# A change to a kernel

A Trainium2 kernel in raw Bass. Each change is traced through the code before it is run; then its result is given, and at the end why.

## The inputs

From the reference program:

~~~python
D_MODEL = 1024
BATCH = 1
SEQ = 128
DEPTH = 1
DEC_BATCH = 1
DEC_SEQ = 256
PAST_LEN = 128
GRID_W = 64
POOL_WIDTH = 512
POOL_GROUPS = 4
POOL_GROUP_DIM = POOL_WIDTH // POOL_GROUPS
POOL_WINDOWS = (2, 4, 8, 16)
MLSTM_HEADS = 4
MLSTM_HEAD_DIM = 128
MLSTM_WIDTH = MLSTM_HEADS * MLSTM_HEAD_DIM
MIX_WIDTH = POOL_WIDTH + MLSTM_WIDTH
N_DIR = 2
GATE_COLS = N_DIR * 2 * MLSTM_HEADS
IN_COLS = POOL_WIDTH + 4 * MLSTM_WIDTH + GATE_COLS
CHUNK = 64
N_EXPERTS = 64
TOP_K = 6
N_EXPERT_GROUPS = 8
TOPK_GROUPS = 4
EXPERT_DIM = 256
SHARED_DIM = 256
ROUTED_SCALE = 2.5
N_MOD = 6
EPS = 1e-6
kernel_name = "hybrid_pool_mlstm_moe_flow_step"
_drawn_inputs = setup_inputs
def setup_inputs(seed: int = 0) -> dict:
    key = jax.random.key(seed)
    ks = jax.random.split(key, 26)
    D = D_MODEL
    H, Dh = MLSTM_HEADS, MLSTM_HEAD_DIM
    def nrm(k, shape, s):
        return jax.random.normal(k, shape, jnp.float32) * s
    def gain(k):
        return 1.0 + nrm(k, (DEPTH, D), 0.05)
    b_i = nrm(ks[0], (DEPTH, N_DIR, 1, H), 0.1)
    b_f = 3.0 + 3.0 * jax.random.uniform(ks[1], (DEPTH, N_DIR, 1, H), jnp.float32)
    return {
        "x_prompt": nrm(ks[2], (BATCH, SEQ, D), 1.0),
        "x_sample": nrm(ks[3], (DEC_BATCH, DEC_SEQ, D), 1.0),
        "state_C": nrm(ks[4], (DEC_BATCH, DEPTH, N_DIR, H, Dh, Dh), 0.3),
        "state_n": nrm(ks[5], (DEC_BATCH, DEPTH, N_DIR, H, Dh), 0.3),
        "state_m": nrm(ks[6], (DEC_BATCH, DEPTH, N_DIR, H), 1.0),
        "c": nrm(ks[7], (DEC_BATCH, D), 1.0),
        "c_ctx": nrm(ks[8], (D,), 1.0),
        "w_ada": nrm(ks[9], (DEPTH, D, N_MOD * D), 0.5 * D ** -0.5),
        "b_ada": nrm(ks[10], (DEPTH, N_MOD * D), 0.1),
        "g_pre_mix": gain(ks[11]),
        "w_in": nrm(ks[12], (DEPTH, D, IN_COLS), D ** -0.5),
        "b_gate": jnp.concatenate([b_i, b_f], axis=2),
        "w_pool": nrm(ks[13], (DEPTH, POOL_GROUPS, POOL_GROUP_DIM, POOL_GROUP_DIM), POOL_GROUP_DIM ** -0.5),
        "pool_scale": 1.0 + nrm(ks[14], (DEPTH, POOL_WIDTH), 0.1),
        "w_out": nrm(ks[15], (DEPTH, MIX_WIDTH, D), MIX_WIDTH ** -0.5),
        "g_post_mix": gain(ks[16]),
        "g_pre_ffn": gain(ks[17]),
        "w_router": nrm(ks[18], (DEPTH, D, N_EXPERTS), D ** -0.5),
        "b_router": nrm(ks[19], (DEPTH, N_EXPERTS), 0.01),
        "w_expert_gu": nrm(ks[20], (DEPTH, N_EXPERTS, D, 2 * EXPERT_DIM), D ** -0.5),
        "w_expert_down": nrm(ks[21], (DEPTH, N_EXPERTS, EXPERT_DIM, D), EXPERT_DIM ** -0.5),
        "w_shared_gu": nrm(ks[22], (DEPTH, D, 2 * SHARED_DIM), D ** -0.5),
        "w_shared_down": nrm(ks[23], (DEPTH, SHARED_DIM, D), SHARED_DIM ** -0.5),
        "g_post_ffn": gain(ks[24]),
    }
def setup_inputs(seed=0):
    import zlib
    import numpy as np
    out = dict(_drawn_inputs(seed))
    spreads = {}
    factors = {'g_post_ffn': 4.048}
    for name, (base, spread) in spreads.items():
        noise = np.random.default_rng([zlib.crc32(name.encode()), seed]).standard_normal(out[name].shape)
        drawn = base * np.exp(spread * noise) if base else spread * noise
        out[name] = __import__('jax').numpy.asarray(drawn.astype(out[name].dtype))
    for name, factor in factors.items():
        out[name] = (out[name] * factor).astype(out[name].dtype)
    return out
~~~

## The kernel

This version passes the check below. Parts that the changes do not touch are left out, as marked.

~~~python
from contextlib import ExitStack
import numpy as np
import concourse.bass as bass
from concourse import mybir
P = 128
D = 1024
NC = D // P
T_CTX, T_LAT = 128, 256
T = T_CTX + T_LAT
NT = T // P
GRID_W = 64
WINDOWS = (2, 4, 8, 16)
# ... lines 13 to 17 left out
NE = 64
# ... lines 19 to 28 left out
ROUNDS = T // CAP - 1
N_OVER = (T * TOPK) // (CAP + 1) + 1
N_OVER += N_OVER % 2
N_TAB = NE + N_OVER + 2
MAIN_PAIRS = NE // 2
OVER_PAIRS = N_OVER // 2
# ... lines 35 to 40 left out
AX = mybir.AxisListType
C_IDENT = 0
# ... lines 43 to 75 left out
    def __init__(self, engine, semaphore, count=0):
        self.engine, self.semaphore, self.count = engine, semaphore, count
    def add(self, instruction):
        instruction.then_inc(self.semaphore, 1)
        self.count = self.count + 1
    def wait(self):
        self.engine.wait_ge(self.semaphore, self.count)
    def link(self, instruction):
        self.add(instruction)
        self.wait()
def build_layer(nc, t_in, t_out):
    with ExitStack() as ctx:
        cursor = [(nc.sbuf_base + 31) // 32 * 32]
        def at(name, shape, offset, dt=F32):
            return nc.alloc_sbuf_tensor_at(name, shape, dt, offset=offset)
        def place(name, shape, dt=F32):
            n = int(np.prod(shape[1:])) * 4
            n = (n + 31) // 32 * 32
            o = cursor[0]
            cursor[0] += n
            return nc.alloc_sbuf_tensor_at(name, shape, dt, offset=o)
        def region(nbytes):
            o = cursor[0]
            cursor[0] += nbytes
            return o
        def sem(name):
            return ctx.enter_context(nc.semaphore(name))
        w_gu, w_dn, w_lo, tail = [], [], [], []
        for s in range(SLOTS):
            w_lo.append(at(f"w_lo{s}", [P, NC, 2 * F], cursor[0], F32R))
            w_gu.append(place(f"w_gu{s}", [P, NC, 2 * F]))
            tail.append(cursor[0])
            w_dn.append(place(f"w_dn{s}", [P, 2, D]))
        x = place("x", [P, NT, D])
        tT_lo = at("tT_lo", [P, NC, T], cursor[0], F32R)
        hT = place("hT", [P, NC, T])
        w_hi = [at(f"w_hi{k}", [P, NC // 2, MW], tail[k], F32R) for k in range(2)]
# ... lines 113 to 118 stand in the diff
        small = place("small", [P, 48])
        scT = place("scT", [P, NC, 32])
        table_e = place("table_e", [1, N_TAB + 2], I32)
        BC = region(24576)
        Z = region(49152)
        assert cursor[0] <= nc.sbuf_usable_end, (cursor[0], nc.sbuf_usable_end)
        ident = const[:, C_IDENT:C_IDENT + P]
        tri = const[:, C_TRI:C_TRI + P]
        ones = const[:, C_ONES:C_ONES + P]
        iota = const[:, C_IOTA:C_IOTA + NE]
        def mask(d):
            return const[:, C_MASK + d * P:C_MASK + (d + 1) * P]
        xn = at("xn", [P, NT, D], BC)
        g_in = at("g_in", [36, T], BC)
        g_lf = at("g_lf", [36, T], BC + 1536)
        g_t = at("g_t", [36, T], BC + 3072)
        g_b = at("g_b", [36, T], BC + 4608)
        g_u = at("g_u", [36, T], BC + 6144)
        g_mx = at("g_mx", [36, T], BC + 7680)
        em = [at("em0", [P, NT, P], BC), at("em1", [P, NT, P], BC + 9280)]
        nd = [at("nd0", [P, NT, DV], BC + 6144), at("nd1", [P, NT, DV], BC + 7712)]
        kw = [at("kw0", [P, DH], BC + 10816), at("kw1", [P, DH], BC + 11328)]
        wgp = at("wgp", [P, NC, 100], BC + 12288)
        wgs = at("wgs", [P, NC, 16], BC + 15488)
        e_t = [at("e0", [P, 4, P], BC + 15104), at("e1", [P, 4, P], BC + 17152)]
        p_t = [at("p0", [P, 4, P], BC + 19200), at("p1", [P, 4, P], BC + 21248)]
        dT = [at("dT0", [P, T], BC + 15104), at("dT1", [P, T], BC + 17152)]
        w_pool = at("w_pool", [P, len(WINDOWS), P], BC + 21248)
        g_nat = at("g_nat", [36, 3, T], BC + 15104)
        bc = at("bc", [P, 6, D], BC)
        hgT = at("hgT", [P, NC, P], BC)
        y_hi = at("y_hi", [P, D], BC + 4096, F32R)
        y_lo = at("y_lo", [P, D], BC + 8192, F32R)
        sil = at("sil", [P, F], BC + 12288)
# ... lines 153 to 163 stand in the diff
        hsum = at("hsum", [P, NT, MW], Z)
        o_tok = at("o_tok", [P, NT, MW], Z + 6144)
        qT = at("qT", [P, H, T], Z + 12288)
        kT = at("kT", [P, H, T], Z + 18432)
        v1 = at("v1", [P, NT, H, DV], Z + 24576)
        k_tok = at("k_tok", [P, MW], Z + 30784)
        poolm = at("poolm", [P, len(WINDOWS), T_CTX + 2 * T_LAT], Z + 32832)
        c0n = at("c0n", [P, 2 * H, DV], Z + 43072)
        gT = at("gT", [P, 3, NT, 2 * H], Z + 47200)
        emT = at("emT", [P, NT, 2 * H], Z + 47488)
        modT = at("modT", [P, 2, NC, 2], Z + 47584)
        h_hi = at("h_hi", [P, NT, NC, P], Z, F32R)
        h_lo = at("h_lo", [P, NT, NC, P], Z + 12288, F32R)
        junk = at("junk", [P, D], Z + 36864)
        tn = at("tn", [P, D], Z + 24576)
        hp = at("hp", [P, NC, P], Z + 28672)
        hg = at("hg", [P, 2, 512], Z + 32768)
        f_acc = at("f_acc", [P, NT, D], Z + 36864)
        R = Z + 32768
# ... lines 183 to 187 left out
        top2 = at("top2", [P, NT * NG, 8], Z + 24576)
        gext = at("gext", [P, NT, NG + 4], Z + 25344)
        gout = at("gout", [P, NT, NG + 4], Z + 25536)
        best = at("best", [P, NT, 8], Z + 25728)
        flags = at("flags", [NE, ROUNDS, NE], Z + 26112)
        index = at("index", [NE, ROUNDS, NE], Z + 27392)
        match = at("match", [NE, ROUNDS, NE], Z + 28672)
        match2 = at("match2", [NE, ROUNDS, NE], Z + 29952)
        items = at("items", [NE, 8], Z + 31232)
        diag_e = at("diag_e", [NE, NE], Z + 31264)
        diag_r = at("diag_r", [NE, NE], Z + 31520)
        sum_sq = small[:, 0:3]
        rstd = small[:, 3:6]
# ... lines 201 to 210 left out
        psum = ctx.enter_context(nc.psum_tensor("psum", [P, 8 * 512], F32))
        def bank(b, a=0, z=512):
            return psum[:, 512 * b + a:512 * b + z]
        x_in, ct_in, const_in = sem("x_in"), sem("ct_in"), sem("const_in")
        rows_in, gate_in, pool_in = sem("rows_in"), sem("gate_in"), sem("pool_in")
        state_in, router_in, grow2_in = sem("state_in"), sem("router_in"), sem("grow2_in")
        gu_in = [sem(f"gu_in{s}") for s in range(SLOTS)]
        dn_in = [sem(f"dn_in{s}") for s in range(SLOTS)]
        gu_used = [sem(f"gu_used{s}") for s in range(SLOTS)]
        dn_used = [sem(f"dn_used{s}") for s in range(SLOTS)]
        out_sem, m_out = sem("out_sem"), sem("m_out")
        dve_own, act_own = sem("dve_own"), sem("act_own")
        zeroed, sc_ready, sq_ready, xn_ready = sem("zeroed"), sem("sc_ready"), sem("sq_ready"), sem("xn_ready")
        xT_done, mod_ready, modT_done, modT_ready = (
            sem("xT_done"), sem("mod_ready"), sem("modT_done"), sem("modT_ready"))
        mod_a_ready, h1_act, h1_dve = sem("mod_a_ready"), sem("h1_act"), sem("h1_dve")
        wgp_ready, gates_done, gates_read, z_done, z_act, z_dve = (
            sem("wgp_ready"), sem("gates_done"), sem("gates_read"), sem("z_done"), sem("z_act"), sem("z_dve"))
        abs_ready, soft_ready, scans_ready, w_ready, nat_ready = (
            sem("abs_ready"), sem("soft_ready"), sem("scans_ready"), sem("w_ready"), sem("nat_ready"))
        gT_done, gT_ready, em_ready, ktok_done, ktok_ready = (
            sem("gT_done"), sem("gT_ready"), sem("em_ready"), sem("ktok_done"), sem("ktok_ready"))
        w_hi_ready, w_lo_ready, half_used = sem("w_hi_ready"), sem("w_lo_ready"), sem("half_used")
        th_ready, tl_ready, mhi_ready = sem("th_ready"), sem("tl_ready"), sem("mhi_ready")
        dT_done, dT_ready, yp_done, yp_ready = sem("dT_done"), sem("dT_ready"), sem("yp_done"), sem("yp_ready")
        st_done, nm_done, masked, e_ready, p_ready = (
            sem("st_done"), sem("nm_done"), sem("masked"), sem("e_ready"), sem("p_ready"))
        pv_read = sem("pv_read")
        pv_done, nd_ready, unit_ready, kw_ready, c_ready = (
            sem("pv_done"), sem("nd_ready"), sem("unit_ready"), sem("kw_ready"), sem("c_ready"))
        yml_ready, mT_done, mT_ready, bc_done, bc_ready, mods_final = (
            sem("yml_ready"), sem("mT_done"), sem("mT_ready"), sem("bc_done"), sem("bc_ready"), sem("mods_final"))
        wo_done, msq, tn_ready, x1_ready, xsq, hp_ready, hi_ready, lo_ready = (
            sem("wo_done"), sem("msq"), sem("tn_ready"), sem("x1_ready"), sem("xsq"), sem("hp_ready"),
            sem("hi_ready"), sem("lo_ready"))
        h2T_done, h2T_ready = sem("h2T_done"), sem("h2T_ready")
        logit_done, prob_ready, emask_ready, pos_done, item_ready, tab_done, tab_ready = (
            sem("logit_done"), sem("prob_ready"), sem("emask_ready"), sem("pos_done"), sem("item_ready"),
            sem("tab_done"), sem("tab_ready"))
        sh_gu_done = sem("sh_gu_done")
        silu_ready, a_ready, aT_done, actT_ready = (
# ... lines 252 to 258 stand in the diff
        w_in = t_in["w_in"][0].rearrange("(c p) n -> p c n", p=P)
        w_out = t_in["w_out"][0].rearrange("(c p) n -> p c n", p=P)
        w_sgu = t_in["w_shared_gu"][0].rearrange("(p c) n -> p c n", c=NC)
        w_sdn = t_in["w_shared_down"][0].rearrange("(p j) n -> p j n", j=2)
        w_egu = t_in["w_expert_gu"][0].rearrange("e (p c) n -> e p c n", c=NC)
        w_edn = t_in["w_expert_down"][0].rearrange("e (p j) n -> e p j n", j=2)
        COL = {"u": 0, "q": MW, "k": 2 * MW, "v": 3 * MW, "o": 4 * MW}
        order = ["a0", "a1", "a2", "a3", "q", "a4", "a5", "k", "a6", "a7", "v", "a8", "a9", "o", "u",
                 "w0", "w1", "a10", "a11", "s"]
        chunk = {name: i for i, name in enumerate(order)}
        PRE = len(order) // SLOTS
# ... lines 270 to 307 left out
        def low(engine, k):
# ... lines 309 to 312 left out
            engine.tensor_tensor(w_lo[s][:, cs, :], w_gu[s][:, cs, :], w_hi[half][:, :, :].bitcast(F32), ALU.subtract)\
# ... lines 314 to 350 left out
        def _(sp):
# ... lines 352 to 377 left out
            n_pairs = sp.value_load(table_e[0:1, N_TAB:N_TAB + 1], min_val=0, max_val=OVER_PAIRS)
            def over_pair(jj, q):
                for half in range(2):
                    s = 2 * q + half
                    e = sp.value_load(table_e[0:1, bass.ds(jj * 4 + (NE + s), 1)], min_val=0, max_val=NE - 1)
# ... lines 383 to 388 left out
            with sp.If(n_pairs > 0):
                over_pair(0, 0)
            with sp.Else():
                sp.nop()
            with sp.If(n_pairs > 1):
                over_pair(0, 1)
                with sp.Fori(1, OVER_PAIRS // 2) as jj:
                    for q in range(2):
                        with sp.If(jj * 2 + q < n_pairs):
                            over_pair(jj, q)
                        with sp.Else():
                            sp.nop()
            with sp.Else():
                sp.nop()
# ... lines 403 to 409 left out
        def _(a):
            own = Chain(a, act_own)
            a.wait_ge(zeroed, 1)
# ... lines 413 to 572 left out
            def sh_silu(i):
# ... lines 574 to 577 left out
                if i:
                    a.wait_ge(a_ready, i)
# ... lines 580 to 611 left out
            def hg_evac(p):
                for n in range(2):
                    a.wait_ge(gathered, p * 2 + (n + 1))
                    a.activation(hg[:, n, :], bank(n), ACT.Copy).then_inc(hg_ready, 1)
            def hgT_evac(p):
                for n in range(2):
                    a.wait_ge(hgT_done, p * 2 + (n + 1))
                    a.activation(hgT[:, 4 * n:4 * n + 4, :].rearrange("p c s -> p (c s)"), bank(n), ACT.Copy)\
                        .then_inc(hgT_ready, 1)
            def pair(it, q):
# ... lines 622 to 624 left out
                a.wait_ge(a_ready, p + NT)
# ... lines 626 to 633 left out
            with a.Fori(0, MAIN_PAIRS // 2) as it:
# ... lines 635 to 637 left out
            n_pairs = a.value_load(table_e[0:1, N_TAB:N_TAB + 1], min_val=0, max_val=OVER_PAIRS)
            with a.If(n_pairs > 0):
                pair(MAIN_PAIRS // 2, 0)
            with a.Else():
                a.nop()
            with a.If(n_pairs > 1):
                pair(MAIN_PAIRS // 2, 1)
                with a.Fori(1, OVER_PAIRS // 2) as jj:
                    for q in range(2):
                        with a.If(jj * 2 + q < n_pairs):
                            pair(jj + MAIN_PAIRS // 2, q)
                        with a.Else():
                            a.nop()
            with a.Else():
                a.nop()
            last = n_pairs * 6 + (6 * MAIN_PAIRS + 6)
            own.link(a.activation(sum_sq2[:, 0:1], eps, ACT.Sqrt))
            for i in range(NT):
                a.wait_ge(f_added, last + (2 * i + 2))
                own.link(a.activation(hp[:, :, :].rearrange("p c q -> p (c q)"), f_acc[:, i, :], ACT.Square, accum_out=sum_sq[:, i:i + 1]))
# ... lines 658 to 660 left out
        def _(v):
# ... lines 662 to 665 left out
            v.memset(eps, EPS).then_inc(zeroed, 1)
            own.add(v.memset(modrow[:, :, :], 0.0))
            v.memset(grow[:, :, :, :], 0.0).then_inc(zeroed, 1)
# ... lines 669 to 672 left out
            own.link(v.reciprocal(rstd, sum_sq))
            for i in range(NT):
                v.tensor_scalar(xn[:, i, :], x[:, i, :], rstd[:, i:i + 1], None, ALU.mult).then_inc(xn_ready, 1)
# ... lines 676 to 682 left out
            def one_plus(i, g):
                return v.scalar_tensor_tensor(modrow[:, i:i + 2, :], modrow[:, i:i + 2, :], 1.0, grow[:, g, :, :],
                                              ALU.add, ALU.mult)
# ... lines 686 to 697 left out
            for c in range(NC // 2):
                for m, (lo, hi) in enumerate(((0, T_CTX), (T_CTX, T))):
                    v.tensor_scalar(hT[:, c, lo:hi], psum[:, T * c + lo:T * c + hi], modT[:, 1, c, m:m + 1],
                                    modT[:, 0, c, m:m + 1], ALU.mult, ALU.add).then_inc(h1_dve, 1)
            low(v, 0)
            for half in range(2):
# ... lines 704 to 706 left out
                v.tensor_tensor(tT_lo[:, cs, :], hT[:, cs, :], tT_hi[half][:, :, :].bitcast(F32), ALU.subtract)\
# ... lines 708 to 717 left out
            v.scalar_tensor_tensor(g_t[:, :], g_lf[:, :], -1.0, g_lf[:, :], ALU.mult, ALU.max).then_inc(abs_ready, 1)
            own.link(v.tensor_scalar(g_lf[:, :], g_lf[:, :], 0.0, None, ALU.min))
            v.wait_ge(soft_ready, 1)
            own.link(v.tensor_tensor(g_lf[:, :], g_lf[:, :], g_t[:, :], ALU.subtract))
# ... lines 722 to 725 left out
            own.link(v.tensor_tensor(g_u[:, :], g_in[:, :], g_b[:, :], ALU.subtract))
# ... lines 727 to 729 left out
            own.add(v.tensor_scalar(g_lf[:, :], g_mx[:, :], -1.0, None, ALU.mult))
# ... lines 731 to 749 left out
            v.tensor_tensor(modrow[:, 4:6, :], modrow[:, 4:6, :], grow[:, 1, :, :], ALU.mult).then_inc(mods_final, 1)
            one_plus(8, 2).then_inc(mods_final, 1)
# ... lines 752 to 754 left out
            def outputs(n):
# ... lines 756 to 763 left out
                own.link(v.scalar_tensor_tensor(den, raw, -1.0, raw, ALU.mult, ALU.max))
                own.link(v.tensor_tensor(den, den, emT[:, :, row:row + 1].rearrange("p i o -> p (i o)"), ALU.max))
                own.link(v.reciprocal(rden, den))
                for i in range(NT):
                    dst = hsum[:, i, DH * h:DH * (h + 1)]
                    if d == 0:
                        ins = v.tensor_scalar(dst, t[:, i, 0:DH], rden[:, i:i + 1], None, ALU.mult)
                    else:
                        ins = v.scalar_tensor_tensor(dst, t[:, i, 0:DH], rden[:, i:i + 1], dst, ALU.mult, ALU.add)
# ... lines 773 to 785 left out
            def probabilities(n):
# ... lines 787 to 794 left out
                own.add(v.tensor_tensor(p_t[n % 2][:, 0:cut, :], e_t[n % 2][:, 0:cut, :],
                                        bank(sa, 0, P * cut).rearrange("p (b t) -> p b t", b=cut), ALU.mult))
                v.tensor_tensor(p_t[n % 2][:, cut:4, :], e_t[n % 2][:, cut:4, :],
                                rest.rearrange("p (b t) -> p b t", b=4 - cut), ALU.mult).then_inc(p_ready, 1)
# ... lines 799 to 808 left out
            for i in range(NT):
                v.tensor_tensor(hsum[:, i, :], hsum[:, i, :], o_tok[:, i, :], ALU.mult).then_inc(yml_ready, 1)
            for i in range(NT):
                v.wait_ge(mhi_ready, i + 1)
                v.tensor_tensor(tT_lo[:, 4:8, P * i:P * i + P], bank(6 + i % 2).rearrange("p (h t) -> p h t", h=H),
                                tT_hi[1][:, :, P * i:P * i + P].bitcast(F32), ALU.subtract).then_inc(mT_ready, 1)
            def bcast(k, i):
                return bc[:, k + 3 * (i > 0), :]
            def mix_normed(i):
                v.wait_ge(msq, i + 1)
                own.link(v.reciprocal(rstd[:, i:i + 1], sum_sq[:, i:i + 1]))
# ... lines 820 to 822 left out
                v.scalar_tensor_tensor(tn[:, :], bank(2 * i, 0, 1024), rstd[:, i:i + 1], bcast(0, i), ALU.mult, ALU.mult)\
                    .then_inc(tn_ready, 1)
            def modulated(i):
# ... lines 826 to 833 left out
                own.link(v.scalar_tensor_tensor(flat, x[:, i, :].rearrange("p (q c) -> p q c", c=NC), rstd2[:, i:i + 1],
                                                bcast(1, i).rearrange("p (q c) -> p q c", c=NC), ALU.mult, ALU.mult))
                v.tensor_tensor(flat, flat, bcast(2, i).rearrange("p (q c) -> p q c", c=NC), ALU.add).then_inc(hp_ready, 1)
            def residual(i):
                v.wait_ge(tn_ready, i + 1)
                v.tensor_tensor(x[:, i, :], x[:, i, :], tn[:, :], ALU.add).then_inc(x1_ready, 1)
            def low_part(i):
                v.wait_ge(hi_ready, i + 1)
                v.tensor_tensor(h_lo[:, i, :, :], hp[:, :, :], h_hi[:, i, :, :].bitcast(F32), ALU.subtract)\
# ... lines 843 to 858 left out
            def sh_a(i):
# ... lines 860 to 862 left out
                v.tensor_tensor(act[:, :, :].rearrange("s j q -> s q j"), sil[:, :].rearrange("s (q j) -> s q j", j=2),
                                bank(SH_BANK[i], F, 2 * F).rearrange("s (q j) -> s q j", j=2), ALU.mult)\
                    .then_inc(a_ready, 1)
# ... lines 866 to 887 left out
            own.link(v.tensor_scalar(gext[:, :, 0:NG], gsel, BIG, NEG, ALU.mult, ALU.add))
            for i in range(NT):
                own.add(v.tensor_tensor(ext[:, i, 0:NE].rearrange("p (g e) -> p g e", g=NG),
                                        biased[:, i, :].rearrange("p (g e) -> p g e", g=NG),
                                        gsel[:, i, :].unsqueeze(2).broadcast_to([P, NG, NE // NG]), ALU.mult))
# ... lines 893 to 905 left out
            v.tensor_scalar(emask[:, :, :], chosen[:, :, 0:NE], 3 * NEG, None, ALU.is_equal).then_inc(emask_ready, 1)
            v.wait_ge(emask_ready, 1)
            def f_first(i):
                if i == 0:
                    v.wait_ge(out_sem, 32)
                for n in range(2):
# ... lines 912 to 915 left out
                    v.tensor_copy(f_acc[:, i, 512 * n:512 * (n + 1)], bank(5 + n)).then_inc(f_added, 1)
            sh_a(1)
            v.wait_ge(grow2_in, 32)
            v.tensor_tensor(modrow[:, 10:12, :], modrow[:, 10:12, :], grow[:, 0, :, :], ALU.mult).then_inc(grow2_ready, 1)
            own.link(v.tensor_tensor(comb[:, :, :], s_prob[:, :, :], emask[:, :, :], ALU.mult))
            own.link(v.tensor_reduce(wsum, comb[:, :, :], AX.X, ALU.add))
            own.link(v.reciprocal(wsum, wsum))
            for i in range(NT):
                own.add(v.tensor_scalar(comb[:, i, :], comb[:, i, :], wsum[:, i:i + 1], ROUTED_SCALE, ALU.mult, ALU.mult))
            own.wait()
            own.link(v.tensor_copy(comb2[:, :, :, 0], comb[:, :, :]))
            own.link(v.tensor_tensor(comb2[:, :, :, 1], comb[:, :, :], comb2[:, :, :, 0].bitcast(F32), ALU.subtract))
            v.wait_ge(pos_done, 1)
            ranks = bank(3, 0, NT * NE).rearrange("p (i e) -> p i e", i=NT)
            own.link(v.scalar_tensor_tensor(posm[:, :, :], ranks, 1.0, emask[:, :, :], ALU.add, ALU.mult))
            own.link(v.tensor_scalar(posm[:, :, :], posm[:, :, :], -1.0, None, ALU.add))
            own.add(v.tensor_copy(table_e[0:1, 0:NE], const[0:1, C_IOTA:C_IOTA + NE]))
            own.add(v.memset(rank0[:, 0:NE], 0.0))
            own.wait()
            def make_onehot(p, par):
# ... lines 936 to 942 stand in the diff
                                              rank0[:, bass.ds(item, 1)], posm[:, i, bass.ds(e, 1)], ALU.add, ALU.is_equal)
# ... lines 944 to 960 stand in the diff
            own.wait()
            fl = flags[:, :, :].rearrange("p r e -> p (r e)")
            ix = index[:, :, :].rearrange("p r e -> p (r e)")
            own.link(v.tensor_tensor_scan(ix, fl, fl, 0.0, ALU.add, ALU.bypass))
            mt = match[:, :, :].rearrange("p r e -> p (r e)")
            own.link(v.scalar_tensor_tensor(mt, ix, const[0:NE, C_RANK:C_RANK + 1], fl, ALU.is_equal, ALU.mult))
            own.link(v.tensor_tensor(match2[:, :, :], match[:, :, :],
                                     const[0:NE, C_IOTA:C_IOTA + NE].unsqueeze(1).broadcast_to([NE, ROUNDS, NE]), ALU.mult))
            own.link(v.tensor_reduce(items[:, 0:1], match2[:, :, :].rearrange("p r e -> p (r e)"), AX.X, ALU.add))
            own.link(v.tensor_tensor(match2[:, :, :], match[:, :, :],
                                     const[0:NE, C_ROUND:C_END].unsqueeze(2).broadcast_to([NE, ROUNDS, NE]), ALU.mult))
            own.link(v.tensor_reduce(items[:, 1:2], match2[:, :, :].rearrange("p r e -> p (r e)"), AX.X, ALU.add))
            own.link(v.tensor_scalar(items[:, 1:2], items[:, 1:2], FAR, None, ALU.add))
            own.add(v.tensor_scalar(diag_e[:, :], ident[0:NE, 0:NE], items[:, 0:1], None, ALU.mult))
            v.tensor_scalar(diag_r[:, :], ident[0:NE, 0:NE], items[:, 1:2], None, ALU.mult).then_inc(item_ready, 1)
            v.wait_ge(tab_done, 1)
            own.add(v.tensor_copy(table_e[0:1, NE:N_TAB], bank(4, 0, N_TAB - NE)[0:1, :]))
            own.add(v.tensor_copy(rank0[:, NE:N_TAB], bank(4, NE, NE + N_TAB - NE)))
# ... lines 979 to 984 stand in the diff
            f_first(2)
            count0 = own.count
# ... lines 987 to 993 stand in the diff
                v.wait_ge(wsl_ready, p * 2 + 2)
# ... lines 995 to 1004 stand in the diff
            def f_add(p, parts=range(6)):
                for c in parts:
                    i, n = divmod(c, 2)
                    v.wait_ge(f_done, p * 6 + (5 + c + 1))
                    v.wait_ge(f_added, p * 6 + (c + 1))
                    dst = f_acc[:, i, 512 * n:512 * (n + 1)]
                    v.tensor_tensor(dst, dst, bank(5 + n), ALU.add).then_inc(f_added, 1)
            with v.Fori(0, MAIN_PAIRS // 2) as it:
                for q in range(2):
                    pair(it, q)
            n_pairs = v.value_load(table_e[0:1, N_TAB:N_TAB + 1], min_val=0, max_val=OVER_PAIRS)
            with v.If(n_pairs > 0):
                pair(MAIN_PAIRS // 2, 0)
            with v.Else():
                v.nop()
            with v.If(n_pairs > 1):
                pair(MAIN_PAIRS // 2, 1)
                with v.Fori(1, OVER_PAIRS // 2) as jj:
                    for q in range(2):
                        with v.If(jj * 2 + q < n_pairs):
                            pair(jj + MAIN_PAIRS // 2, q)
                        with v.Else():
                            v.nop()
            with v.Else():
                v.nop()
            own.count = n_pairs * STEPS + (count0 + STEPS * MAIN_PAIRS)
            last = n_pairs + MAIN_PAIRS
# ... lines 1032 to 1042 stand in the diff
            gated(0)
            f_add(last, range(2, 4))
            result(0)
            gated(1)
            f_add(last, range(4, 6))
            result(1)
            gated(2)
            result(2)
        @block.gpsimd
        def _(g):
            g.wait_ge(zeroed, 2)
            ada_rows = t_in["b_ada"][0].rearrange("(i j x) -> j i x", i=12, j=4)
# ... lines 1055 to 1061 left out
                for d in range(2):
                    g.dma_start(b_gate[32 * d:32 * d + H, :], t_in["b_gate"][0, d].rearrange("g h -> h g"))\
                        .then_inc(gate_in, 16)
                    g.dma_start(m0[32 * d:32 * d + H, :], t_in["state_m"][0, 0, d].rearrange("(h o) -> h o", o=1))\
                        .then_inc(gate_in, 16)
            g.wait_ge(w_lo_ready, 1)
            for k in range(1, 12):
                low(g, k)
            g.wait_ge(th_ready, 3)
            g.tensor_tensor(tT_lo[:, 0:4, :], hT[:, 0:4, :], tT_hi[0][:, :, :].bitcast(F32), ALU.subtract).then_inc(tl_ready, 1)
            low(g, 12)
            low(g, 13)
# ... lines 1074 to 1083 stand in the diff
                n = chunk[f"a{i}"]
                s = n % SLOTS
                if i == 0:
                    t.wait_ge(sc_ready, 1)
                t.wait_ge(gu_in[s], 16 * (n // SLOTS + 1))
                b = 6 + i % 2
                if i >= 4:
                    t.wait_ge(mod_ready, max(i - 1, 4))
                for c in range(NC):
                    for j in range(4):
                        ins = t.matmul(bank(b, P * (i % 4), P * (i % 4) + P)[32 * j:32 * j + 32, :],
                                       scT[:, c, :], w_gu[s][:, c, P * j:P * j + P],
# ... lines 1096 to 1100 left out
            for i in range(NT):
                t.wait_ge(xn_ready, i + 1)
                for c in range(NC):
                    ins = t.transpose(psum[:, T * c + P * i:T * c + P * i + P], xn[:, i, P * c:P * c + P], ident)
# ... lines 1105 to 1108 left out
            for i in range(4):
                ins = t.matmul(bank(6, P + 8 * i, P + 8 * i + 8), modrow[:, i, :],
                               ident.rearrange("p (j r) -> p j r", j=4)[:, :, 0:2], start=True, stop=True)
# ... lines 1112 to 1148 left out
            for w in "qkvou":
# ... lines 1150 to 1156 left out
                if w == "v":
                    t.wait_ge(w_ready, 2)
                    t.wait_ge(nat_ready, 9)
                    for a_ in range(3):
                        for tile in range(NT):
                            col = T + 24 * a_ + 8 * tile
                            ins = t.matmul(bank(1, col, col + 2 * H), g_nat[:, a_, P * tile:P * tile + P],
                                           ident[0:36, 0:64].rearrange("p (d r) -> p d r", d=2)[:, :, 0:H],
# ... lines 1165 to 1170 left out
            for h in range(H):
                ins = t.transpose(bank(0, DH * h, DH * (h + 1)), kT[:, h, 0:P], ident)
# ... lines 1173 to 1244 left out
            for i in range(NT):
# ... lines 1246 to 1251 left out
                for h in range(H):
                    ins = t.transpose(bank(6 + i % 2, P * h, P * h + P), hsum[:, i, DH * h:DH * (h + 1)], ident)
                ins.then_inc(mT_done, 1)
            BC_ROWS = ((4, 0), (8, 0), (6, 0), (4, 1), (8, 1), (6, 1))
            def row_over_partitions(i, m, b):
                for j in range(4):
                    row = 32 * j + m
                    ins = t.matmul(bank(b, P * j, P * j + P), ident[:, row:row + 1].broadcast_to([P, P]),
                                   modrow[:, i, :], start=True, stop=True)
                return ins
            def rows_over_partitions(first, m, b):
                row_over_partitions(first, m, b)
                return row_over_partitions(first + 1, m, b + 1)
            t.wait_ge(mods_final, 2)
# ... lines 1266 to 1282 left out
            def tokens_T(i):
                t.wait_ge(hp_ready, i + 1)
                for c in range(NC):
                    ins = t.transpose(bank(2 * i, P * c, P * c + P), hp[:, c, :], ident)
# ... lines 1287 to 1296 left out
            def transposes(count):
                t.wait_ge(a_ready, count)
                for j in range(2):
                    ins = t.transpose(bank(7, P * j, P * j + P), act[:, j, :], ident)
# ... lines 1301 to 1329 left out
            t.wait_ge(emask_ready, 1)
            for i in range(NT):
                for k in range(i + 1):
                    t.matmul(bank(3, NE * i, NE * (i + 1)), tri if k == i else ones, emask[:, k, :],
                             start=(k == 0), stop=(k == i))
            for k in range(NT):
                ins = t.matmul(bank(3, NT * NE, NT * NE + NE), ones, emask[:, k, :], start=(k == 0), stop=(k == 2))
            ins.then_inc(pos_done, 1)
            t.wait_ge(prob_ready, 1)
            sh_down(0)
            transposes(2)
# ... lines 1341 to 1350 stand in the diff
                    i, part = every[k]
                    ins = t.matmul(bank(n), onehot[par][:, i, :], part[:, i, 4 * n:4 * n + 4, :],
                                   start=(k == 0), stop=(k == len(every) - 1))
                if every[k] == every[-1]:
                    ins.then_inc(gathered, 1)
            def gathered_T(p, n):
                t.wait_ge(hg_ready, p * 2 + (n + 1))
# ... lines 1358 to 1376 stand in the diff
                    for half, s in enumerate(slots):
                        rows = slice(CAP * half, CAP * (half + 1))
                        ins = t.matmul(bank(2)[rows, :], hgT[:, c, rows], w_gu[s][:, c, :],
                                       start=(c == 0), stop=(c == NC - 1), tile_position=(0, CAP * half))
# ... lines 1381 to 1407 stand in the diff
                for n in range(2):
                    for j in range(2):
                        for half, s in enumerate(slots):
                            rows = slice(CAP * half, CAP * (half + 1))
                            ins = t.matmul(bank(3 + n)[rows, :], actT[:, j, rows], w_dn[s][:, j, 512 * n:512 * (n + 1)],
                                           start=(j == 0), stop=(j == 1), tile_position=(0, CAP * half))
                            if n == 1 and j == 1:
                                ins.then_inc(dn_used[s], 1)
            t.wait_ge(hi_ready, NT)
# ... lines 1417 to 1423 stand in the diff
                gathered_T(0, n)
            t.wait_ge(item_ready, 1)
            t.matmul(bank(4, 0, NE), ones[0:NE, :], diag_e[:, :], start=True, stop=True)
            t.matmul(bank(4, NE, 2 * NE), ones[0:NE, :], diag_r[:, :], start=True, stop=True).then_inc(tab_done, 1)
            with t.Fori(0, MAIN_PAIRS // 2) as it:
                for q in range(2):
# ... lines 1430 to 1435 stand in the diff
                t.nop()
            with t.If(n_pairs > 1):
                pair(MAIN_PAIRS // 2, 1)
                with t.Fori(1, OVER_PAIRS // 2) as jj:
                    for q in range(2):
                        with t.If(jj * 2 + q < n_pairs):
                            pair(jj + MAIN_PAIRS // 2, q)
                        with t.Else():
# ... lines 1444 to 1449 stand in the diff
            row_over_partitions(11, 0, 1).then_inc(gf_done, 1)
# ... lines 1451 to 1461 stand in the diff
_OUTS = [(1, T_CTX, D), (1, T_LAT, D), (1, 1, 2, H, DH, DH), (1, 1, 2, H, DH), (1, 1, 2, H)]
def kernel(**inputs):
    import concourse.bacc as _bacc
    from concourse.bass_utils import run_bass_kernel_spmd as _run
    nc = _bacc.Bacc("TRN2", target_bir_lowering=False, num_devices=1)
    arrays, t_in = {}, {}
    for name in _INS:
        arrays[f"in_{name}"] = np.ascontiguousarray(inputs[name])
    arrays["in_shape_constants"] = shape_constants()
    arrays["in_pool_constants"] = pool_constants()
    for key, a in arrays.items():
# ... lines 1473 to 1477 left out
~~~

## The check

Each version is built for the chip and then run in the instruction-level simulator with its race detector on. The run must end, and the outputs must be finite and agree with the reference within bounds. A version can fail by a data race, a semaphore race, a deadlock, NaN or inf, wrong values, a read of memory that it has not written, or a refusal by the build. The simulator fills memory that was never written with NaN and refuses most reads of bytes that still belong to an earlier tile.

## Change 1, to the kernel above

~~~diff
--- before.py
+++ after.py
@@ -113,6 +113,7 @@
         tT_hi = [at(f"tT_hi{k}", [P, NC // 2, T], tail[2 + k], F32R) for k in range(2)]
         const = place("const", [P, C_END])
         modrow = place("modrow", [P, 12, P])
+        ident_w = at("ident_w", [P, NT, P + 4], cursor[0] + 1024, F32R)
         grow = place("grow", [P, 3, 2, P])
         w_router = place("w_router", [P, NC, NE])
         b_router = place("b_router", [P, NE])
@@ -153,11 +154,10 @@
         act = at("act", [P, 2, P], BC + 13312)
         actT = at("actT", [P, 2, P], BC + 14336)
         onehot = [at("onehot0", [P, NT, P], BC + 15360, F32R), at("onehot1", [P, NT, P], BC + 16896, F32R)]
-        onehotT = at("onehotT", [P, T], BC + 18432, F32R)
+        onehotT = [at("onehotT0", [P, NT, P], BC + 18432, F32R), at("onehotT1", [P, NT, P], Z + 24576, F32R)]
         posm = at("posm", [P, NT, NE], BC + 19968)
         comb = at("comb", [P, NT, NE], BC + 20736)
         comb2 = at("comb2", [P, NT, NE, 2], BC + 21984, F32R)
-        cpair = at("cpair", [P, NT, 4], BC + 23520, F32R)
         wsl = at("wsl", [P, 2], BC + 21536)
         rank0 = at("rank0", [P, N_TAB], BC + 21568)
         u_tok = at("u_tok", [P, NT, MW], Z)
@@ -252,7 +252,7 @@
             sem("silu_ready"), sem("a_ready"), sem("aT_done"), sem("actT_ready"))
         f_done, f_added = sem("f_done"), sem("f_added")
         oh_ready, gathered, hg_ready, wsl_ready = sem("oh_ready"), sem("gathered"), sem("hg_ready"), sem("wsl_ready")
-        wsl_done, hgT_done, hgT_ready = sem("wsl_done"), sem("hgT_done"), sem("hgT_ready")
+        hgT_done, hgT_ready, ident_ready = sem("hgT_done"), sem("hgT_ready"), sem("ident_ready")
         ohT_done, ohT_ready, yhi_ready, y_ready = sem("ohT_done"), sem("ohT_ready"), sem("yhi_ready"), sem("y_ready")
         grow2_ready, gf_done, fsq, y_out = sem("grow2_ready"), sem("gf_done"), sem("fsq"), sem("y_out")
         w_ada = t_in["w_ada"][0].rearrange("(p c) n -> p c n", c=NC)
@@ -936,7 +936,7 @@
                 for half in range(2):
                     item = p * 2 + half
                     e = v.value_load(table_e[0:1, bass.ds(item, 1)], min_val=0, max_val=NE - 1)
-                    own.add(v.tensor_copy(cpair[:, :, 2 * half:2 * half + 2],
+                    own.add(v.tensor_copy(ident_w[:, :, P + 2 * half:P + 2 * half + 2],
                                           comb2[:, :, bass.ds(e, 1), :].rearrange("p i o w -> p i (o w)")))
                     for i in range(NT):
                         ins = v.tensor_scalar(onehot[par][:, i, CAP * half:CAP * (half + 1)], iota,
@@ -944,17 +944,19 @@
                         if (half, i) != (1, NT - 1):
                             own.add(ins)
                 ins.then_inc(oh_ready, 1)
-            def slot_weights(p, par):
-                v.wait_ge(wsl_done, p + 1)
+            def onehot_T(p, par):
+                v.wait_ge(ohT_done, p + 1)
+                tiles = bank(2, 0, (P + 4) * NT).rearrange("p (i x) -> p i x", i=NT)
+                v.tensor_copy(onehotT[par][:, :, :], tiles[:, :, 0:P]).then_inc(ohT_ready, 1)
                 for half in range(2):
                     q = slice(CAP * half, CAP * (half + 1))
-                    two = bank(7, 500 + 2 * half, 502 + 2 * half)
-                    v.tensor_reduce(wsl[q, par:par + 1], two[q, :], AX.X, ALU.add).then_inc(wsl_ready, 1)
+                    v.tensor_reduce(wsl[q, par:par + 1], tiles[q, :, P + 2 * half:P + 2 * half + 2], AX.XY, ALU.add)\
+                        .then_inc(wsl_ready, 1)
             f_first(0)
             sh_a(2)
             make_onehot(0, 0)
             f_first(1)
-            slot_weights(0, 0)
+            onehot_T(0, 0)
             counts = bank(3, NT * NE, NT * NE + NE)[0:NE, :]
             for r in range(ROUNDS):
                 own.add(v.tensor_scalar(flags[:, r, :], counts, float(CAP * (r + 1)), None, ALU.is_gt))
@@ -979,6 +981,10 @@
             own.link(v.tensor_scalar(match[0:1, 0, 0:OVER_PAIRS], const[0:1, C_IOTA:C_IOTA + OVER_PAIRS], 2.0,
                                      index[0:1, ROUNDS - 1, NE - 1:NE], ALU.mult, ALU.is_lt))
             own.link(v.tensor_reduce(items[0:1, 2:3], match[0:1, 0, 0:OVER_PAIRS], AX.X, ALU.add))
+            by_parity = match[0:1, 0, 0:OVER_PAIRS + OVER_PAIRS % 2].rearrange("p (n two) -> p two n", two=2)
+            own.link(v.tensor_reduce(items[0:1, 3:5], by_parity, AX.X, ALU.add))
+            own.link(v.tensor_tensor(items[0:1, 3:4], items[0:1, 3:4], items[0:1, 4:5], ALU.subtract))
+            own.link(v.tensor_copy(table_e[0:1, N_TAB + 1:N_TAB + 2], items[0:1, 3:4]))
             v.tensor_copy(table_e[0:1, N_TAB:N_TAB + 1], items[0:1, 2:3]).then_inc(tab_ready, 1)
             v.wait_ge(tab_ready, 1)
             own.wait()
@@ -987,7 +993,7 @@
             def pair(it, q):
                 p = it * 2 + q
                 own.count = it * (2 * STEPS) + (count0 + q * STEPS)
-                v.wait_ge(wsl_done, p + 1)
+                v.wait_ge(ohT_done, p + 1)
                 make_onehot(p + 1, (q + 1) % 2)
                 v.wait_ge(silu_ready, p + (NT + 1))
                 v.wait_ge(aT_done, p + NT)
@@ -995,10 +1001,8 @@
                 v.scalar_tensor_tensor(act[:, :, :].rearrange("s j q -> s q j"), sil[:, :].rearrange("s (q j) -> s q j", j=2),
                                        wsl[:, q:q + 1], bank(2, F, 2 * F).rearrange("s (q j) -> s q j", j=2),
                                        ALU.mult, ALU.mult).then_inc(a_ready, 1)
-                slot_weights(p + 1, (q + 1) % 2)
                 f_add(p)
-                v.wait_ge(ohT_done, p + 1)
-                v.tensor_copy(onehotT[:, :], bank(2, 0, T)).then_inc(ohT_ready, 1)
+                onehot_T(p + 1, (q + 1) % 2)
                 v.wait_ge(yhi_ready, p + 1)
                 v.wait_ge(y_ready, p + 1)
                 v.tensor_tensor(y_lo[:, :], bank(3, 0, 1024), y_hi[:, :].bitcast(F32), ALU.subtract).then_inc(y_ready, 1)
@@ -1032,11 +1036,11 @@
             def gated(i):
                 v.wait_ge(gf_done, 1 if i == 0 else 2)
                 v.wait_ge(f_added, last * 6 + (2 * i + 8))
-                own.link(v.tensor_tensor(tn[:, :], f_acc[:, i, :], bank(0 if i == 0 else 2, 0, 1024), ALU.mult))
+                own.link(v.tensor_tensor(hg[:, :, :].rearrange("p n x -> p (n x)"), f_acc[:, i, :], bank(0 if i == 0 else 2, 0, 1024), ALU.mult))
             def result(i):
                 v.wait_ge(fsq, i + 1)
                 own.link(v.reciprocal(rstd[:, i:i + 1], sum_sq[:, i:i + 1]))
-                v.scalar_tensor_tensor(x[:, i, :], tn[:, :], rstd[:, i:i + 1], x[:, i, :], ALU.mult, ALU.add)\
+                v.scalar_tensor_tensor(x[:, i, :], hg[:, :, :].rearrange("p n x -> p (n x)"), rstd[:, i:i + 1], x[:, i, :], ALU.mult, ALU.add)\
                     .then_inc(y_out, 1)
                 v.wait_ge(y_out, i + 1)
             f_add(last, range(0, 2))
@@ -1074,10 +1078,13 @@
             g.wait_ge(hp_ready, NT)
             g.memset(y_hi[:, :].bitcast(F32), 0.0).then_inc(zeroed, 1)
             g.memset(y_lo[:, :].bitcast(F32), 0.0).then_inc(zeroed, 1)
-            g.wait_ge(zeroed, 4)
-            g.memset(onehotT[:, :].bitcast(F32), 0.0).then_inc(ohT_ready, 1)
-            g.wait_ge(ohT_ready, 1)
-            g.nop().then_inc(y_ready, 1)
+            g.wait_ge(mods_final, 2)
+            for i in range(NT):
+                g.tensor_copy(ident_w[:, i, 0:P], ident).then_inc(zeroed, 1)
+            g.wait_ge(zeroed, 4 + NT)
+            g.nop().then_inc(ident_ready, 1)
+            g.wait_ge(emask_ready, 1)
+            g.memset(onehotT[1][:, :, :].bitcast(F32), 0.0).then_inc(y_ready, 1)
         @block.tensor
         def _(t):
             def ada(i):
@@ -1341,10 +1348,11 @@
             sh_down(1)
             transposes(3)
             sh_down(2)
-            def slot_weights(p, par):
+            def onehot_T(par):
                 for i in range(NT):
-                    ins = t.matmul(bank(7, 500, 504), onehot[par][:, i, :], cpair[:, i, :], start=(i == 0), stop=(i == NT - 1))
-                ins.then_inc(wsl_done, 1)
+                    ins = t.matmul(bank(2, (P + 4) * i, (P + 4) * (i + 1)), onehot[par][:, i, :], ident_w[:, i, :],
+                                   start=True, stop=True)
+                ins.then_inc(ohT_done, 1)
             def gather(par, n, parts):
                 every = [(i, part) for i in range(NT) for part in (h_hi, h_lo)]
                 for k in parts:
@@ -1358,19 +1366,19 @@
                 for c in range(4):
                     ins = t.transpose(bank(n, P * c, P * c + P), hg[:, n, P * c:P * c + P], ident)
                 ins.then_inc(hgT_done, 1)
-            def combine(p, c):
+            def combine(p, c, par):
                 i, n = divmod(c, 2)
                 t.wait_ge(f_added, p * 6 + (c + 5))
                 for part in (y_hi, y_lo):
-                    ins = t.matmul(bank(5 + n), onehotT[:, P * i:P * i + P], part[:, 512 * n:512 * (n + 1)],
+                    ins = t.matmul(bank(5 + n), onehotT[par][:, i, :], part[:, 512 * n:512 * (n + 1)],
                                    start=(part is y_hi), stop=(part is y_lo))
                 ins.then_inc(f_done, 1)
             def pair(it, q):
                 p = it * 2 + q
                 slots = (2 * q, 2 * q + 1)
                 t.wait_ge(hgT_ready, p * 2 + 2)
-                t.wait_ge(a_ready, p + NT)
                 t.wait_ge(ohT_ready, p + 1)
+                t.wait_ge(wsl_ready, p * 2 + 2)
                 for s in slots:
                     t.wait_ge(gu_in[s], it * 16 + 16 * (PRE + 1))
                 for c in range(NC):
@@ -1381,27 +1389,22 @@
                         if c == NC - 1:
                             ins.then_inc(gu_used[s], 1)
                 t.wait_ge(oh_ready, p + 2)
-                t.wait_ge(wsl_ready, p * 2 + 2)
                 nxt = (q + 1) % 2
-                slot_weights(p + 1, nxt)
                 t.wait_ge(y_ready, p + 1)
                 gather(nxt, 0, (0, 1, 2))
-                combine(p, 0)
+                combine(p, 0, nxt)
                 gather(nxt, 0, (3, 4, 5))
-                combine(p, 1)
+                combine(p, 1, nxt)
                 gather(nxt, 1, (0, 1, 2))
-                combine(p, 2)
+                combine(p, 2, nxt)
                 gather(nxt, 1, (3, 4, 5))
-                combine(p, 3)
-                t.wait_ge(wsl_ready, p * 2 + 4)
+                combine(p, 3, nxt)
                 transposes(p + (NT + 1))
-                combine(p, 4)
+                combine(p, 4, nxt)
                 gathered_T(p + 1, 0)
-                combine(p, 5)
+                combine(p, 5, nxt)
                 gathered_T(p + 1, 1)
-                for i in range(NT):
-                    ins = t.transpose(bank(2, P * i, P * i + P), onehot[q][:, i, :].bitcast(F32), ident)
-                ins.then_inc(ohT_done, 1)
+                onehot_T(nxt)
                 t.wait_ge(actT_ready, p + (NT + 1))
                 for s in slots:
                     t.wait_ge(dn_in[s], it * 16 + 16 * (1 + dn_base(s)))
@@ -1417,7 +1420,8 @@
             t.wait_ge(lo_ready, NT)
             t.wait_ge(oh_ready, 1)
             t.wait_ge(a_ready, 2)
-            slot_weights(0, 0)
+            t.wait_ge(ident_ready, 1)
+            onehot_T(0)
             for n in range(2):
                 gather(0, n, range(6))
             for n in range(2):
@@ -1430,6 +1434,7 @@
                     pair(it, q)
             t.wait_ge(tab_ready, 1)
             n_pairs = t.value_load(table_e[0:1, N_TAB:N_TAB + 1], min_val=0, max_val=OVER_PAIRS)
+            odd = t.value_load(table_e[0:1, N_TAB + 1:N_TAB + 2], min_val=0, max_val=1)
             with t.If(n_pairs > 0):
                 pair(MAIN_PAIRS // 2, 0)
             with t.Else():
@@ -1444,6 +1449,9 @@
                             t.nop()
             with t.Else():
                 t.nop()
+            def last_outputs(par, parts):
+                for c in parts:
+                    combine(n_pairs + MAIN_PAIRS, c, par)
             t.wait_ge(grow2_ready, 1)
             t.wait_ge(hgT_ready, n_pairs * 2 + (2 * MAIN_PAIRS + 2))
             row_over_partitions(10, 0, 0)
@@ -1451,11 +1459,15 @@
             t.wait_ge(ohT_ready, n_pairs + (MAIN_PAIRS + 1))
             row_over_partitions(10, 1, 2)
             t.wait_ge(y_ready, n_pairs + (MAIN_PAIRS + 1))
-            for c in range(2):
-                combine(n_pairs + MAIN_PAIRS, c)
+            with t.If(odd > 0):
+                last_outputs(0, range(0, 2))
+            with t.Else():
+                last_outputs(1, range(0, 2))
             row_over_partitions(11, 1, 3).then_inc(gf_done, 1)
-            for c in range(2, 6):
-                combine(n_pairs + MAIN_PAIRS, c)
+            with t.If(odd > 0):
+                last_outputs(0, range(2, 6))
+            with t.Else():
+                last_outputs(1, range(2, 6))
 _INS = ["x_prompt", "x_sample", "state_C", "state_n", "state_m", "c", "c_ctx", "w_ada", "b_ada", "g_pre_mix", "w_in",
         "b_gate", "w_pool", "pool_scale", "w_out", "g_post_mix", "g_pre_ffn", "w_router", "b_router", "w_expert_gu",
         "w_expert_down", "w_shared_gu", "w_shared_down", "g_post_ffn"]
~~~

### Trace

1. Hunks in order.
 - 113: `ident_w` [P, 3, 132] F32R at `cursor[0] + 1024`, laid over `grow`.
 - 153: `onehotT` becomes two tiles, at BC+18432 and Z+24576; `cpair` goes.
 - 252: `wsl_done` goes, `ident_ready` comes.
 - 936/944: `make_onehot` writes weights into `ident_w` columns 128..131; `slot_weights` becomes `onehot_T`, with a copy and two reduces out of bank 2.
 - 979: parity into `table_e[N_TAB+1]`.
 - 987/995: `pair` on v waits `ohT_done`; `onehot_T` follows `f_add`.
 - 1032: `gated`/`result` use `hg` instead of `tn`.
 - 1074: gpsimd fills `ident_w`, zeroes `onehotT[1]`, gives `ident_ready` and `y_ready`.
 - 1341–1417: the PE's `onehot_T` into bank 2, `combine` with a parity, waits moved.
 - 1430–1461: `odd`, two If blocks, `last_outputs`.

2. Does `ident_w` destroy a live part of `grow`? `grow` has 1024 bytes per g. `ident_w` takes 3·132·4 = 1584 bytes, from 1024 to 2608, so only g = 1 and g = 2. Their late readers are `grow[:, 1, :, :]` and `one_plus(8, 2)`, each giving `mods_final`; gpsimd has `g.wait_ge(mods_final, 2)` before its copies. The later product reads `grow[:, 0, :, :]`, untouched. The v writes to columns 128..131 follow those reads on the same queue, with v's own waits on later v instructions (`own.link`, `own.wait`) between. Closed.

3. Semaphore `zeroed`: v gives 2, gpsimd's y memsets make 4, three copies make 7, and `g.wait_ge(zeroed, 4 + NT)` is 7. Then `ident_ready` is 1, which the PE awaits before `onehot_T(0)`. The nop's increment comes after a completed wait, so it is a true signal. `oh_ready` covers the weight columns.

4. `onehotT[1]` spans Z+24576 to Z+26112. `top2`, `gext`, `gout` and `best` (ending at 25824) lie there; `flags` starts exactly at 26112. The memset waits `emask_ready`, after the router work on v. Its completion makes `y_ready` 1; pair 0 waits `y_ready` ≥ 1, and `combine(0, c, 1)` reads zeros from `onehotT[1]`, `y_hi` and `y_lo`. Written before read.

5. Arithmetic of the new matmul: columns 132·i to 132·(i+1), ending at 396, fit bank 2. `onehot.T @ identity` gives slots by tokens, as `combine` needs for its stationary operand; the four extra columns give per-tile weights, and `AX.XY` over [64, 3, 2] sums tiles and hi/lo. Each matmul has `start=True` on disjoint columns with no accumulation, so clearing the bank's bits loses nothing, by the PSUM page of the Trainium skill.

6. Counts in the loop. Before it, the PE gives `ohT_done` 1 and v gives `ohT_ready` 1, `wsl_ready` 2. Pair 0 on the PE waits `ohT_ready` 1 and `wsl_ready` 2, then gate/up writes bank 2. `transposes(4)` awaits `a_ready`, so v has finished with bank 2 before `onehot_T(1)` writes it, and `ohT_done` becomes 2. v then copies and reduces: `ohT_ready` 2, `wsl_ready` 4. Pair 1 waits 2 and 4. At p = 31 the waits are 32 and 64. Both are needed, since the reduces follow the copy.

7. Does a wait cycle form? v in `pair` reaches `f_add(p)` after silu, and the PE's `combine(p, 2)` needs `f_added` 6p+7, which `f_add` supplies. v's `onehot_T` then needs the PE's `onehot_T(nxt)`, issued after all combines. `y_lo` follows. No cycle among the printed lines. Overwriting `onehotT[nxt]` is safe: `f_add` has awaited all six combines. `make_onehot(p+1)` awaits `ohT_done` p+1, so `ident_w` columns of item p are consumed. Its seven own additions are unchanged, so STEPS holds.

8. Parity. The prefix mask's even positions less its odd positions is 1 exactly for an odd `n_pairs`. The last pair's index is 32 + n_pairs − 1, whose parity is 0 when `n_pairs` is odd; `last_outputs(0)` agrees. The copy into `N_TAB + 1` is linked before `tab_ready`, and `table_e` has N_TAB+2 columns.

9. `gated` into `hg`: it waits `gf_done`, given on the PE after the final `gathered_T`. `result` is the reader, on v. Safe.

10. The tail, taken with N = n_pairs + 32 pairs. The last v sequence in `onehot_T(N)` is: `v.tensor_copy(onehotT[par]..., tiles[:, :, 0:P]).then_inc(ohT_ready, 1)`, then two `v.tensor_reduce(wsl[q, par:par + 1], tiles[q, :, P + 2 * half:...])` giving `wsl_ready`. All three read bank 2. The PE's tail is `t.wait_ge(ohT_ready, n_pairs + (MAIN_PAIRS + 1))`, then at once `row_over_partitions(10, 1, 2)`, which writes bank 2, columns 0..511, on all partitions. The count N+1 is reached when the copy completes, with both reduces outstanding.

11. Does another wait cover the reduces? The waits on the PE after its last `onehot_T` and before that write are `actT_ready` and `dn_in` in the last pair, `tab_ready` if `n_pairs` is 0, then `grow2_ready`, `hgT_ready` 2N+2 and `ohT_ready` N+1. `actT_ready`, `hgT_ready` and `dn_in` come from work upstream of the reduces; `grow2_ready` and `tab_ready` are from the prologue. The first signals v gives after the copy are `wsl_ready` 2N+1 and 2N+2, which only the next `pair` would await, and there is none. `y_ready` N+1 would cover it, but its wait stands after the write. In the earlier version the copy was v's last bank 2 reader, so `ohT_ready` sufficed; now it signals too early.

12. The overlap is real: reduce columns such as 128..131, 260..263 and 392..395 lie inside the row write, and the PSUM page makes same bank and quadrant access by two engines a collision even at other columns. The unused weights make no difference to the detector.

13. Forecast: buffers, counts and parity close; the unordered PE write against v's two reduces of bank 2 in the epilogue occurs on every input. Values would probably still be right, since those weights are never used. A data race is expected first.

Verdict before the run: it fails with a data race (chance of passing: 6 in 100).

### Result

The version failed with a data race.

~~~text
PsumBankConflict: PSUM bank conflict (core 0): PE WRITE(psum) and the earlier DVE READ(psum) both use PSUM bank 2, partitions 0-31, and nothing orders them: the earlier instruction is DVE instruction #914 and engine PE is only synchronized with DVE instructions through #913.
Prior Instruction I-2082 : DVE TensorReduce out=[dt.float32@wsl_114_set+1:[[2, 64], [1, 1]]] in=[dt.float32@psum_set+1152:[[4096, 64], [132, 3], [1, 2]]] op=AluOpType.add axis=AxisListType.XY  update:S[wsl_ready]++1
Current Instruction I-4826 :  PE Matmult wait:S[ohT_ready]>=R[PE_tmp_4823] out=[dt.float32@psum_set+1024:[[4096, 128], [1, 128]]] in=[dt.float32@modrow_69_set+1280:[[1536, 128], [1, 128]], dt.float32@const_68_set+1:[[710, 128], [0, 128]]] start_tensor_calc=True stop_tensor_calc=True tile_size=(128, 128) tile_position=(0, 0) 
~~~

## Trying a fix

Steps 10 and 11 found it: I-2082, DVE #914, is an epilogue-exposed `wsl` reduce; I-4826 is the PE row write waiting only for `ohT_ready`, the copy #913. The PE needs `wsl_ready` 2N+2 before that write, keeping v's order unchanged.

~~~diff
--- before.py
+++ after.py
@@ -1458,4 +1458,5 @@
             row_over_partitions(11, 0, 1).then_inc(gf_done, 1)
             t.wait_ge(ohT_ready, n_pairs + (MAIN_PAIRS + 1))
+            t.wait_ge(wsl_ready, n_pairs * 2 + (2 * MAIN_PAIRS + 2))
             row_over_partitions(10, 1, 2)
             t.wait_ge(y_ready, n_pairs + (MAIN_PAIRS + 1))
~~~

The prologue gives `wsl_ready` 2 and each of the N = `n_pairs + MAIN_PAIRS` pairs gives 2 more, so 2N+2 means that both final reduces have left bank 2. Those reduces directly follow the copy and wait for nothing in the PE's tail, so no cycle arises. The kept `ohT_ready` wait still covers `onehotT`. The remaining risk is a second fault in the left-out tail lines or in the parity branches, which seems small. Chance of passing: 88 in 100.

The patched version passed the check.

The pass confirms that the added wait closes the reported conflict and exposes no second fault; the patched version was not run on a chip. It cures the fault and gives up only the overlap of `row_over_partitions(10, 1, 2)` with the two reduces. The `ohT_ready` wait before it is now covered but harmless. No further place needs mending in the printed lines: `pair` already waits for `wsl_ready` before its gate/up matmuls.

## Why change 1 failed

The row write begins with columns other than those that the reported reduce reads. The PSUM page of the Trainium skill decides: two engines on one bank and quadrant collide even at disjoint columns. Before the change the weights were reduced out of bank 7, so `ohT_ready` released bank 2 in full.

By that page a chip that overlaps them raises `PSUM_COLLISION` and ends with status 1004; not run.

The trace in hindsight. Steps 10 and 11 decided it and hold.

Step 6 is false in "Both are needed, since the reduces follow the copy". Because the reduces follow the copy on v's in-order queue, `wsl_ready` at 2p+2 already covers it, and `t.wait_ge(ohT_ready, p + 1)` in `pair` adds no order. The patched version keeps it, which does no harm.

Step 2's list of readers of `grow`, and step 4's router work before `emask_ready`, rested partly on left-out lines. The patched version keeps the `ident_w` overlay, the second `onehotT` and the `odd` branches, and its pass found no fault in them in the simulator.

To carry over. When a change adds readers of a PSUM bank behind the instruction that carries the release semaphore, recheck every later access to that bank by another engine, the epilogue outside the loop included, against the last reader, and compare by bank and quadrant instead of by column.
